# A change to a kernel

A Trainium2 kernel in Tile. Each change is traced through the code before it is run; then its result is given, and at the end why.

## The inputs

From the reference program:

~~~python
D_MODEL = 2048
BATCH = 1
SEQ = 512
DEPTH = 1
CHUNK = 64
N_MIXERS = 2
EPS = 1e-6
SSM_EXPAND = 2
D_INNER = SSM_EXPAND * D_MODEL
SSM_HEADDIM = 64
SSM_HEADS = D_INNER // SSM_HEADDIM
SSM_GROUPS = 8
SSM_HEADS_PER_GROUP = SSM_HEADS // SSM_GROUPS
SSM_STATE = 128
SSM_CONV = 4
SSD_CHUNK = CHUNK
CONV_DIM = D_INNER + 2 * SSM_GROUPS * SSM_STATE
SSM_IN = D_INNER + CONV_DIM + SSM_HEADS
DT_MIN = 1e-3
DT_MAX = 1e-1
POOL_EXPAND = 2
D_POOL = POOL_EXPAND * D_MODEL
POOL_WINDOWS = (2, 4, 8, 16)
POOL_GROUPS = len(POOL_WINDOWS)
POOL_GROUP_DIM = D_POOL // POOL_GROUPS
kernel_name = "hybrid_ssd_multiscale_pool_trunk"
_drawn_inputs = setup_inputs
def setup_inputs(seed: int = 0) -> dict:
    key = jax.random.key(seed)
    ks = jax.random.split(key, 20)
    n_a = (DEPTH + N_MIXERS - 1) // N_MIXERS
    n_b = DEPTH // N_MIXERS
    f32 = jnp.float32
    x = jax.random.normal(ks[0], (BATCH, SEQ, D_MODEL), f32)
    ln_g = 1.0 + 0.05 * jax.random.normal(ks[1], (DEPTH, D_MODEL), f32)
    final_g = 1.0 + 0.05 * jax.random.normal(ks[2], (D_MODEL,), f32)
    ssm_w_in = jax.random.normal(ks[3], (n_a, D_MODEL, SSM_IN), f32) * D_MODEL ** -0.5
    ssm_conv_w = jax.random.normal(ks[4], (n_a, SSM_CONV, CONV_DIM), f32) * SSM_CONV ** -0.5
    ssm_conv_b = 0.01 * jax.random.normal(ks[5], (n_a, CONV_DIM), f32)
    u_dt = jax.random.uniform(ks[6], (n_a, SSM_HEADS), f32)
    dt0 = jnp.exp(u_dt * (np.log(DT_MAX) - np.log(DT_MIN)) + np.log(DT_MIN))
    ssm_dt_bias = dt0 + jnp.log(-jnp.expm1(-dt0))
    ssm_a_log = jnp.log(jax.random.uniform(ks[7], (n_a, SSM_HEADS), f32, 1.0, 16.0))
    ssm_d = 1.0 + 0.1 * jax.random.normal(ks[8], (n_a, SSM_HEADS), f32)
    ssm_norm_g = 1.0 + 0.05 * jax.random.normal(ks[9], (n_a, D_INNER), f32)
    ssm_w_out = jax.random.normal(ks[10], (n_a, D_INNER, D_MODEL), f32) * D_INNER ** -0.5
    pool_w_in = jax.random.normal(ks[11], (n_b, D_MODEL, 2 * D_POOL), f32) * D_MODEL ** -0.5
    pool_w_group = jax.random.normal(ks[12], (n_b, POOL_GROUPS, POOL_GROUP_DIM, POOL_GROUP_DIM), f32) * POOL_GROUP_DIM ** -0.5
    pool_scale = 1.0 + 0.1 * jax.random.normal(ks[13], (n_b, D_POOL), f32)
    pool_w_out = jax.random.normal(ks[14], (n_b, D_POOL, D_MODEL), f32) * D_POOL ** -0.5
    return {"x": x, "ln_g": ln_g, "final_g": final_g,
            "ssm_w_in": ssm_w_in, "ssm_conv_w": ssm_conv_w, "ssm_conv_b": ssm_conv_b,
            "ssm_dt_bias": ssm_dt_bias, "ssm_a_log": ssm_a_log, "ssm_d": ssm_d,
            "ssm_norm_g": ssm_norm_g, "ssm_w_out": ssm_w_out,
            "pool_w_in": pool_w_in, "pool_w_group": pool_w_group,
            "pool_scale": pool_scale, "pool_w_out": pool_w_out}
def setup_inputs(seed=0):
    import zlib
    import numpy as np
    out = dict(_drawn_inputs(seed))
    spreads = {}
    factors = {'ssm_conv_b': 5.767}
    for name, (base, spread) in spreads.items():
        noise = np.random.default_rng([zlib.crc32(name.encode()), seed]).standard_normal(out[name].shape)
        drawn = base * np.exp(spread * noise) if base else spread * noise
        out[name] = __import__('jax').numpy.asarray(drawn.astype(out[name].dtype))
    for name, factor in factors.items():
        out[name] = (out[name] * factor).astype(out[name].dtype)
    return out
~~~

## The kernel

This version passes the check below.

~~~python
from contextlib import ExitStack
import numpy as np
import concourse.bass as bass
import concourse.tile as tile
from concourse import mybir
from concourse._compat import with_exitstack
from concourse.masks import make_identity
F32 = mybir.dt.float32
F32R = mybir.dt.float32r
AF = mybir.ActivationFunctionType
ALU = mybir.AluOpType
MANUAL = {mybir.EngineType.PE, mybir.EngineType.SP, mybir.EngineType.Pool}
P = 128
L = 512
DM = 2048
KT = DM // P
DI = 4096
G = 8
H = 64
HD = 64
NC = L // P
UPG = 4
NU = G * UPG
EPS = 1e-6
KH = KT // 2
LH = L // 2
@with_exitstack
def mamba_layer(ctx: ExitStack, tc: tile.TileContext, d: dict, out: bass.AP):
    nc = tc.nc
    V, S, T, Q = nc.vector, nc.scalar, nc.tensor, nc.gpsimd
    sl = slice(None)
    ctx.enter_context(tc.manual_schedule(engines=MANUAL))
    urgent = tc.high_priority
    const = ctx.enter_context(tc.tile_pool(name="const", bufs=1))
    wp = ctx.enter_context(tc.tile_pool(name="wp", bufs=3))
    dram = ctx.enter_context(tc.tile_pool(name="dram", bufs=1, space=bass.MemoryType.DRAM))
    def psum(name, bufs):
        return tc.tile_pool(name=name, bufs=bufs, space=bass.MemoryType.PSUM)
    ps_mm = ctx.enter_context(psum("ps_mm", 2))
    ph1 = ExitStack()
    sp = ph1.enter_context(tc.tile_pool(name="ssd", bufs=1))
    edge = ctx.enter_context(tc.tile_pool(name="edge", bufs=1, side="right"))
    edge.tile([P, 8], F32, name="edge")
    phx = ExitStack()
    xp = phx.enter_context(tc.tile_pool(name="xhat", bufs=1, side="right"))
    ps_q = ph1.enter_context(psum("ps_q", 1))
    ps_s = ph1.enter_context(psum("ps_s", 2))
    ps_tr = ph1.enter_context(psum("ps_tr", 1))
    ps_yd = ph1.enter_context(psum("ps_yd", 1))
    ps_yo = ph1.enter_context(psum("ps_yo", 1))
    lng = const.tile([P, KT], F32, name="lng")
    S.dma_start(lng, d["lng"])
    one = const.tile([P, 1], F32, name="one")
    V.memset(one, 1.0)
    S.activation(one, one, AF.Identity)
    par = const.tile([P, 48 * 5 + 2 * NU], F32, name="par")
    convw = par[:, 0:192].rearrange("p (t k) -> p t k", k=4)
    convb = par[:, 192:240]
    dskip = par[:, 240:240 + NU]
    ng = par[:, 240 + NU:240 + 2 * NU]
    dab = const.tile([P, 2 * H], F32, name="dab")
    dtb, expa = dab[:, 0:H], dab[:, H:2 * H]
    RB = {"ra": 3, "rb": 1, "rc": 2}
    def load_piece(src, shape, name="ra"):
        raw = wp.tile(shape, F32, name=name, bufs=RB[name])
        nc.sync.dma_start(raw, src)
        return raw
    def split_piece(raw, shape, pool, names=("hi", "lo"), bufs=None):
        hi = pool.tile(shape, F32R, name=names[0], bufs=bufs)
        lo = pool.tile(shape, F32R, name=names[1], bufs=bufs)
        S.copy(out=hi, in_=raw)
        V.tensor_tensor(out=lo, in0=raw, in1=hi, op=ALU.subtract)
        return hi, lo
    def rsqrt_small(dst, ssq, pool, n, width, tag, bufs=1):
        v = pool.tile([P, width], F32, name=f"{tag}_v", bufs=bufs)
        V.tensor_scalar(out=v, in0=ssq, scalar1=1.0 / n, scalar2=EPS, op0=ALU.mult, op1=ALU.add)
        r = pool.tile([P, width], F32, name=f"{tag}_r", bufs=bufs)
        S.activation(r, v, AF.Sqrt)
        V.reciprocal(r, r)
        t = pool.tile([P, width], F32, name=f"{tag}_t", bufs=bufs)
        V.tensor_tensor(out=t, in0=r, in1=r, op=ALU.mult)
        V.tensor_tensor(out=t, in0=t, in1=v, op=ALU.mult)
        V.tensor_scalar(out=t, in0=t, scalar1=-0.5, scalar2=1.5, op0=ALU.mult, op1=ALU.add)
        V.tensor_tensor(out=dst, in0=r, in1=t, op=ALU.mult)
    yscr = [dram.tile([P, UPG, L], F32, name=f"yscr{g}") for g in range(G)]
    cscr = dram.tile([H, L], F32, name="cscr")
    escr = dram.tile([H, 2 * P], F32, name="escr")
    NPL = 8
    seq = [(("B", 0), ("C", 0))]
    for u in range(NU):
        if u % UPG == 2 and u + 2 < NU:
            seq.append((("B", u // UPG + 1), ("C", u // UPG + 1)))
        seq.append((("x", u), ("z", u)))
    plain = [s for pair in (seq[0], seq[1], seq[2], seq[3]) for s in pair]
    quads = [pair if pair[0][0] == "B" else pair[::-1] for pair in seq[NPL // 2:]]
    tile_of = {"z": 0, "x": 32, "B": 64, "C": 72}
    QS = 28
    at = {s: i * KT for i, s in enumerate(plain)}
    for i, pair in enumerate(quads):
        for s in pair:
            at[s] = NPL * KT + i * QS
    END = NPL * KT + len(quads) * QS
    WSH = [P, 8, P]
    OSH = [P, 2, L]
    def every(*pairs):
        return [(s, pairs) for s in range(4)]
    blocks = [[(0, (0,))] + every(0, 1)[1:] + [(0, (1, 2))] + every(2)[1:], (2, 3), every(3, 12), (4, 5),
              every(13), every(14, 15)]
    wo_order = [(p, s) for blk in blocks[:-1] if type(blk) is list for s, pairs in blk for p in pairs]
    def n_pieces(blk):
        return sum(len(pairs) for _, pairs in blk) if type(blk) is list else 0
    QSH = [P, 4, LH]
    base = [END]
    for i, blk in enumerate(blocks):
        late = 4 if i == 0 or type(blocks[i - 1]) is tuple else 0
        base.append(base[-1] + (4 * QS if type(blk) is tuple else 8 * n_pieces(blk) + late))
    def wo_src(p, s):
        return d["wo"][p // 2, s, :, p % 2 * 2:p % 2 * 2 + 2, :]
    pieces = {}
    opieces = {}
    rtag = ("ra", "ra", "rb", "rc")
    def w_half(s, half):
        kind, i = s
        return d["wi"][tile_of[kind] + i, :, half * 8:half * 8 + 8, :]
    def get_piece(n):
        if n < 2 * NPL and n not in pieces:
            pieces[n] = split_piece(load_piece(w_half(plain[n // 2], n % 2), WSH, rtag[n % 4]), WSH, wp)
    def get_out(n, name="ra"):
        if n < len(wo_order) and n not in opieces:
            opieces[n] = split_piece(load_piece(wo_src(*wo_order[n]), OSH, name), OSH,
                                     *((op, ("oh", "ol")) if n % 4 == 3 else (wp,)))
    xh = xp.tile([P, KT, L], F32R, name="xh")
    xl = xp.tile([P, KT, L], F32R, name="xl")
    SSH = [P, 4, LH]
    xr = sp.tile([P, L + 48], F32, name="xr")
    def load_x(k2):
        raw = xp.tile([P, 2, L], F32, name=f"s{k2}")
        n = 2 if k2 else 1
        for j in range(0, 2, n):
            nc.sync.dma_start(raw[:, j:j + n, :], d["xT"][:, 2 * k2 + j:2 * k2 + j + n, :])
        return raw
    def split_x(k2, raw):
        for j in range(2):
            k = 2 * k2 + j
            S.activation(xh[:, k, :], raw[:, j, :], AF.Identity, scale=lng[:, k:k + 1])
            V.scalar_tensor_tensor(out=xl[:, k, :], in0=raw[:, j, :], scalar=lng[:, k:k + 1],
                                   in1=xh[:, k, :].bitcast(F32), op0=ALU.mult, op1=ALU.subtract)
    sx = const.tile([P, L], F32, name="sx")
    ssq = const.tile([P, 2 * NC], F32, name="ssq")
    def square_x(i):
        raw = xp.tile([P, DM // 2], F32, name=f"s{8 + i % 4}")
        nc.sync.dma_start(raw, d["x"][i // 2 * P:(i // 2 + 1) * P, (i % 2) * (DM // 2):(i % 2 + 1) * (DM // 2)])
        S.activation(raw, raw, AF.Square, accum_out=ssq[:, i:i + 1])
    def mm_k(ps, w, k8, k):
        hi, lo = w
        for n, (a, b) in enumerate(((hi, xh), (hi, xl), (lo, xh))):
            for c in (slice(0, LH), slice(LH, L)):
                T.matmul(ps[:, c], a[:, k8, :], b[:, k, c], start=k == 0 and n == 0 and c.start == 0,
                         stop=k == KT - 1 and n == 2 and c.stop == L, skip_group_check=True)
    ps_bc = [ps_yo.tile([P, L], F32, name="yo"), ps_yd.tile([P, L], F32, name="yd")]
    w0, raws, xraw, dts = {}, {}, {}, {}
    def bc_raw(t, half):
        raws[t, half] = wp.tile(WSH, F32, name=rtag[2 * half + t], bufs=RB[rtag[2 * half + t]])
        names, bufs = (("h1h", "h1l"), 1) if t and half else (("hi", "lo"), None)
        w0[t, half] = [wp.tile(WSH, F32R, name=n, bufs=bufs) for n in names]
    def bc_load(t, half, c):
        nc.sync.dma_start(raws[t, half][:, c, :], w_half(plain[t], half)[:, c, :])
    def bc_split(t, half, c):
        raw, (hi, lo) = raws[t, half], w0[t, half]
        S.copy(out=hi[:, c, :], in_=raw[:, c, :])
        V.tensor_tensor(out=lo[:, c, :], in0=raw[:, c, :], in1=hi[:, c, :], op=ALU.subtract)
    q0, q1 = slice(0, 4), slice(4, 8)
    for t in range(2):
        bc_raw(t, 0)
    bc_load(0, 0, q0)
    xraw[0] = load_x(0)
    bc_load(1, 0, q0)
    xraw[1] = load_x(1)
    bc_load(0, 0, q1)
    bc_load(1, 0, q1)
    xraw[2] = load_x(2)
    for k in range(KT):
        if k == 0:
            bc_split(0, 0, q0)
            split_x(0, xraw[0])
            bc_split(1, 0, q0)
        elif k % 2 == 0:
            split_x(k // 2, xraw[k // 2])
        if k >= 8:
            square_x(k - 8)
        if k == 2:
            for t in range(2):
                bc_split(t, 0, q1)
            xraw[3] = load_x(3)
        if k == 4:
            for t in range(2):
                bc_raw(t, 1)
                bc_load(t, 1, sl)
                if t == 0:
                    xraw[4] = load_x(4)
            xraw[5] = load_x(5)
        if k == 6:
            for t in range(2):
                bc_split(t, 1, q0)
            xraw[6] = load_x(6)
            xraw[7] = load_x(7)
        if k == 8:
            for t in range(2):
                bc_split(t, 1, q1)
        if k == 10:
            nc.sync.dma_start(par, d["par"])
            get_piece(4)
            wd = xp.tile([P, KT, HD], F32, name="s0")
            nc.sync.dma_start(wd, d["wdt"])
            nc.sync.dma_start(dab, d["dab"].partition_broadcast(P))
        if k == 12:
            get_piece(5)
        for t in range(2):
            mm_k(ps_bc[t], w0[t, k // 8], k % 8, k)
    ident = const.tile([P, P], F32, name="ident")
    make_identity(nc, ident)
    mask = const.tile([P, 3, P], F32, name="mask")
    Q.memset(mask, 1.0)
    for i in (0, 1):
        Q.affine_select(out=mask[:, i, :], in_=mask[:, i, :], compare_op=ALU.is_ge, fill=0.0, base=0,
                        pattern=[[1, P]], channel_multiplier=-1)
    tri = mask[:, 0, :]
    ones = const.tile([P, P], F32, name="ones")
    Q.memset(ones, 1.0)
    Q.memset(xr[:, 0:3], 0.0)
    rtok = const.tile([P, NC], F32, name="rtok")
    rbc = const.tile([P, L], F32, name="rbc")
    def x_norm():
        st4 = const.tile([P, NC], F32, name="st4")
        V.tensor_tensor(out=st4, in0=ssq[:, 0::2], in1=ssq[:, 1::2], op=ALU.add)
        rsqrt_small(rtok, st4, const, DM, NC, "rx")
        diag = sp.tile([P, NC, P], F32, name="z", bufs=2)
        for c in range(NC):
            V.tensor_scalar(out=diag[:, c, :], in0=ident, scalar1=rtok[:, c:c + 1], scalar2=None, op0=ALU.mult)
        def rest():
            prb = ps_tr.tile([P, L], F32, name="tr")
            for c in range(NC):
                T.matmul(prb[:, c * P:(c + 1) * P], ones, diag[:, c, :], start=True, stop=True)
            V.tensor_copy(out=rbc, in_=prb)
        return rest
    dt = const.tile([P, NC, H], F32, name="dt")
    cs = const.tile([P, NC, H], F32, name="cs")
    nwl = const.tile([P, NC, H], F32, name="nwl")
    win = const.tile([P, 2, H], F32, name="win")
    dts["raw"] = wd
    def dt_load():
        wd = dts["raw"]
        wa = [sp.tile([P, KT // 2, P], F32R, name=n) for n in ("csb", "m")]
        for i in range(2):
            c = slice(i * 8, i * 8 + 8)
            S.copy(out=wa[i][:, :, 0:H], in_=wd[:, c, :])
            V.tensor_tensor(out=wa[i][:, :, H:P], in0=wd[:, c, :], in1=wa[i][:, :, 0:H], op=ALU.subtract)
        dts["w"] = wa
    def dt_mm():
        ps = ps_tr.tile([P, L], F32, name="tr")
        for k in range(KT):
            w = dts["w"][k // 8][:, k % 8, :]
            T.matmul(ps, w, xh[:, k, :], start=k == 0, stop=False)
            T.matmul(ps, w, xl[:, k, :], start=False, stop=k == KT - 1)
        dr = sp.tile([P, L], F32, name="sn")
        with urgent():
            V.tensor_tensor(out=dr, in0=ps, in1=rbc, op=ALU.mult)
        dts["r"] = dr
    def dt_softplus():
        pt = ps_tr.tile([P, NC, P], F32, name="tr")
        for c in range(NC):
            T.transpose(pt[:, c, :], dts["r"][:, c * P:(c + 1) * P], ident)
        t0 = sp.tile([P, NC, H], F32, name="z", bufs=2)
        t1 = sp.tile([P, NC, H], F32, name="bt", bufs=2)
        t2 = sp.tile([P, NC, H], F32, name="z", bufs=2)
        with urgent():
            V.tensor_tensor(out=t0, in0=pt[:, :, 0:H], in1=dtb.unsqueeze(1).to_broadcast([P, NC, H]), op=ALU.add)
            V.tensor_tensor(out=t0, in0=pt[:, :, H:P], in1=t0, op=ALU.add)
        V.scalar_tensor_tensor(out=t1, in0=t0, scalar=-1.0, in1=t0, op0=ALU.mult, op1=ALU.max)
        S.activation(t1, t1, AF.Exp, scale=-1.0)
        V.tensor_scalar(out=t2, in0=t1, scalar1=2.0, scalar2=None, op0=ALU.add)
        V.reciprocal(t2, t2)
        V.tensor_tensor(out=t1, in0=t1, in1=t2, op=ALU.mult)
        V.tensor_tensor(out=t2, in0=t1, in1=t1, op=ALU.mult)
        q = sp.tile([P, NC, H], F32, name="bt", bufs=2)
        V.tensor_scalar(out=q, in0=t2, scalar1=1.0 / 17, scalar2=None, op0=ALU.mult)
        for n in (15, 13, 11, 9, 7, 5, 3):
            V.scalar_tensor_tensor(out=q, in0=q, scalar=1.0 / n, in1=t2, op0=ALU.add, op1=ALU.mult)
        V.scalar_tensor_tensor(out=q, in0=q, scalar=1.0, in1=t1, op0=ALU.add, op1=ALU.mult)
        V.tensor_scalar(out=t0, in0=t0, scalar1=0.0, scalar2=None, op0=ALU.max)
        V.scalar_tensor_tensor(out=dt, in0=q, scalar=2.0, in1=t0, op0=ALU.mult, op1=ALU.add)
        S.activation(expa, expa, AF.Exp)
        V.scalar_tensor_tensor(out=t1, in0=dt, scalar=-1.0, in1=expa.unsqueeze(1).to_broadcast([P, NC, H]),
                               op0=ALU.mult, op1=ALU.mult)
        dts["a"] = t1
    def dt_cumul():
        pc = ps_tr.tile([P, NC, H], F32, name="tr")
        T.matmul(pc, tri, dts["a"], start=True, stop=True)
        with urgent():
            V.tensor_copy(out=cs, in_=pc)
    def dt_sums():
        pl = ps_tr.tile([P, NC, H], F32, name="tr")
        T.matmul(pl, ones, dts["a"], start=True, stop=True)
        with urgent():
            V.tensor_tensor(out=nwl, in0=pl, in1=cs, op=ALU.subtract)
            V.tensor_tensor(out=win[:, 0, :], in0=nwl[:, 0, :], in1=pl[:, 1, :], op=ALU.add)
        V.tensor_copy(out=win[:, 1, :], in_=nwl[:, 1, :])
        S.activation(win, win, AF.Exp)
    def dt_spread():
        pct = ps_tr.tile([H, NC, P], F32, name="tr")
        for c in range(NC):
            T.transpose(pct[:, c, :], cs[:, c, :], ident)
        cst = sp.tile([H, NC, P], F32, name="sn")
        with urgent():
            V.tensor_copy(out=cst, in_=pct)
        nc.sync.dma_start(cscr, cst.rearrange("h c l -> h (c l)"))
        ec = sp.tile([H, 2, P], F32, name="m")
        S.activation(ec[:, 0, :], cst[:, 2, :], AF.Exp)
        S.activation(ec[:, 1, :], cst[:, 3, :], AF.Exp, bias=cst[:, 2, P - 1:P])
        nc.sync.dma_start(escr, ec.rearrange("h c l -> h (c l)"))
    def conv_silu(t, name):
        ca = sp.tile([P, L], F32, name=name, bufs=2)
        V.tensor_scalar(out=ca, in0=xr[:, 3:L + 3], scalar1=convw[:, t, 3:4], scalar2=convb[:, t:t + 1],
                        op0=ALU.mult, op1=ALU.add)
        for k in range(3):
            V.scalar_tensor_tensor(out=ca, in0=xr[:, k:k + L], scalar=convw[:, t, k:k + 1], in1=ca,
                                   op0=ALU.mult, op1=ALU.add)
        with urgent():
            S.activation(ca, ca, AF.Silu)
        return ca
    def normed(ps):
        V.tensor_tensor(out=xr[:, 3:L + 3], in0=ps, in1=rbc, op=ALU.mult)
    def split(src, shape, name, bufs=1):
        hi = sp.tile(shape, F32R, name=name + "h", bufs=bufs)
        lo = sp.tile(shape, F32R, name=name + "l", bufs=bufs)
        S.copy(out=hi, in_=src)
        V.tensor_tensor(out=lo, in0=src, in1=hi, op=ALU.subtract)
        return hi, lo
    gr = [dict() for _ in range(G)]
    un = [dict() for _ in range(NU)]
    def g_b(g):
        gr[g]["B"] = conv_silu(32 + g, "bc")
    def g_bt(g):
        pbt = ps_tr.tile([P, 2, P], F32, name="tr")
        for c in range(2):
            T.transpose(pbt[:, c, :], gr[g]["B"][:, c * P:(c + 1) * P], ident)
        Bt = sp.tile([P, 2, P], F32, name="bt", bufs=2)
        with urgent():
            S.copy(out=Bt, in_=pbt)
        gr[g]["Bt"] = Bt
    def g_c(g):
        gr[g]["C"] = conv_silu(40 + g, "bc")
        gr[g]["Cs"] = split(gr[g]["C"][:, LH:L], [P, LH], "cst", 2)
    def g_cb(g, i):
        if i == 0:
            gr[g]["cbm"] = sp.tile([P, 2, 3, P], F32, name="cbm")
        B, C = gr[g]["B"], gr[g]["C"]
        pcb = (ps_yo if i else ps_yd).tile([P, 3, P], F32, name="yo" if i else "yd")
        s0 = slice(i * 2 * P, i * 2 * P + P)
        s1 = slice(i * 2 * P + P, (i + 1) * 2 * P)
        T.matmul(pcb[:, 0::2, :], B[:, s0], C[:, i * 2 * P:(i + 1) * 2 * P], start=True, stop=True)
        T.matmul(pcb[:, 1, :], B[:, s1], C[:, s1], start=True, stop=True)
        with urgent():
            V.tensor_tensor(out=gr[g]["cbm"][:, i], in0=pcb, in1=mask, op=ALU.mult)
    def u_load(u):
        csb = sp.tile([P, 2, L], F32, name="csb")
        nc.sync.dma_start(csb, cscr[2 * u:2 * u + 2, :].partition_broadcast(P))
        ecs = sp.tile([P, 2 * P], F32, name="ecs", bufs=3)
        for hh in range(2):
            nc.sync.dma_start(ecs[hh * HD:hh * HD + HD, :], escr[2 * u + hh, :].partition_broadcast(HD))
        un[u]["csb"], un[u]["ecs"] = csb, ecs
    def u_decay(u):
        csb, h0, cbm = un[u]["csb"], 2 * u, gr[u // UPG]["cbm"]
        m = sp.tile([P, 2, 6, P], F32, name="m")
        for i in range(2):
            for hh in range(2):
                h = h0 + hh
                la = csb[:, hh, i * 2 * P:i * 2 * P + P]
                lb = csb[:, hh, i * 2 * P + P:(i + 1) * 2 * P]
                S.activation(m[:, i, hh, :], la, AF.Relu, scale=-1.0, bias=cs[:, 2 * i, h:h + 1])
                S.activation(m[:, i, 2 + hh, :], lb, AF.Relu, scale=-1.0, bias=cs[:, 2 * i + 1, h:h + 1])
                S.activation(m[:, i, 4 + hh, :], lb, AF.Exp, bias=nwl[:, 2 * i, h:h + 1])
        S.activation(m[:, :, 0:4, :], m[:, :, 0:4, :], AF.Exp, scale=-1.0)
        m6 = m.rearrange("p c (b h) l -> p (c b) h l", h=2)
        V.tensor_tensor(out=m6, in0=m6, op=ALU.mult,
                        in1=cbm.rearrange("p c b l -> p (c b) l").unsqueeze(2).to_broadcast([P, 6, 2, P]))
        un[u]["m"] = m
    def u_x(u):
        un[u]["xs"] = conv_silu(u, "xs")
    def u_xt(u):
        xs, h0 = un[u]["xs"], 2 * u
        pt = ps_tr.tile([P, NC, 2, HD], F32, name="tr")
        for c in range(NC):
            T.transpose(pt[:, c], xs[:, c * P:(c + 1) * P], ident)
        xd = sp.tile([P, NC, 2, HD], F32, name="xd")
        with urgent():
            V.tensor_tensor(out=xd, in0=pt, in1=dt[:, :, h0:h0 + 2].unsqueeze(3).to_broadcast([P, NC, 2, HD]),
                            op=ALU.mult)
        xw = sp.tile([P, 2, 2, HD], F32, name="xw")
        V.tensor_tensor(out=xw, in0=xd[:, 0:2],
                        in1=win[:, :, h0:h0 + 2].unsqueeze(3).to_broadcast([P, 2, 2, HD]), op=ALU.mult)
        un[u]["xd"], un[u]["xw"] = xd, xw
    def u_state(u):
        pyo = ps_yo.tile([P, 3, P], F32, name="yo")
        Bt, xw = gr[u // UPG]["Bt"], un[u]["xw"]
        for c in range(2):
            T.matmul(pyo[:, 2, :], Bt[:, c, :], xw[:, c].rearrange("p h d -> p (h d)"), start=c == 0, stop=c == 1)
        if u == 0:
            sp.tile([P, 16], F32, name="gap")
        with urgent():
            un[u]["sts"] = split(pyo[:, 2, :], [P, P], "sts")
        un[u]["pyo"] = pyo
    def u_yd(u):
        pyd = ps_yd.tile([P, 2, 2 * P], F32, name="yd")
        xs, x, m = un[u]["xs"], un[u]["xd"], un[u]["m"]
        for i in range(2):
            for hh in range(2):
                r = slice(hh * HD, hh * HD + HD)
                T.matmul(pyd[r, i, :], x[:, 2 * i, hh, :], m[:, i, hh::4, :],
                         start=i == 0, stop=False, skip_group_check=True)
            for hh in range(2):
                r = slice(hh * HD, hh * HD + HD)
                T.matmul(pyd[r, i, P:2 * P], x[:, 2 * i + 1, hh, :], m[:, i, 2 + hh, :],
                         start=False, stop=i == 1, skip_group_check=True)
        y = xs
        V.scalar_tensor_tensor(out=y, in0=xs, scalar=dskip[:, u:u + 1], in1=pyd.rearrange("p c l -> p (c l)"),
                               op0=ALU.mult, op1=ALU.add)
        un[u]["y"], un[u]["pyd"] = y, pyd.rearrange("p c l -> p (c l)")
    def u_yo(u):
        y, ecs, z = un[u]["y"], un[u]["ecs"], un[u]["z"]
        pyo = un[u]["pyo"].rearrange("p b l -> p (b l)")[:, 0:2 * P]
        (ah, al), (bh, bl) = un[u]["sts"], gr[u // UPG]["Cs"]
        T.matmul(pyo, ah, bh, start=True, stop=False)
        T.matmul(pyo, ah, bl, start=False, stop=False)
        T.matmul(pyo, al, bh, start=False, stop=True)
        V.tensor_tensor(out=ecs, in0=pyo, in1=ecs, op=ALU.mult)
        V.tensor_tensor(out=y[:, 2 * P:L], in0=y[:, 2 * P:L], in1=ecs, op=ALU.add)
        V.tensor_tensor(out=z, in0=y, in1=z, op=ALU.mult)
        nc.sync.dma_start(yscr[u // UPG][:, u % UPG, :], z)
        if u == 0:
            S.activation(sx, z, AF.Square)
        else:
            y2 = un[u]["pyd"]
            S.activation(y2, z, AF.Square)
            V.tensor_tensor(out=sx, in0=sx, in1=y2, op=ALU.add)
    lo_, hi_ = slice(0, LH), slice(LH, L)
    form = {}
    def x_forms(g, j):
        k = 4 * g + 2 * j
        n1, n2 = [(sp if n in ("csb", "m") else wp).tile([P, 2, L], F32, name=n, bufs=1)
                  for n in (("csb", "m"), ("h1h", "h1l"))[j]]
        for n, k0 in ((n1, k), (n2, KH + k)):
            nc.sync.dma_start(n, d["xT"][:, k0:k0 + 2, :])
            for i in range(2):
                S.activation(n[:, i, :], n[:, i, :], AF.Identity, scale=lng[:, k0 + i:k0 + i + 1])
        if j == 0:
            for f, s in ((1, 0), (2, 4), (4, 8)):
                form[f, g] = [xp.tile(SSH, F32R, name=f"s{s + 2 * g + i}") for i in range(2)]
        jj = slice(2 * j, 2 * j + 2)
        t = wp.tile([P, 2, 2, LH], F32, name="rc", bufs=2)
        t1, t2 = t[:, 0], t[:, 1]
        def put(f, t):
            hi, lo = [x[:, jj, :] for x in form[f, g]]
            S.copy(out=hi, in_=t)
            V.tensor_tensor(out=lo, in0=t, in1=hi, op=ALU.subtract)
        V.tensor_tensor(out=t1, in0=n2[:, :, hi_], in1=n1[:, :, hi_], op=ALU.subtract)
        V.scalar_tensor_tensor(out=t2, in0=t1, scalar=-1.0, in1=n1[:, :, lo_], op0=ALU.mult, op1=ALU.subtract)
        put(1, t1)
        V.scalar_tensor_tensor(out=t1, in0=t2, scalar=-1.0, in1=n2[:, :, lo_], op0=ALU.mult, op1=ALU.subtract)
        put(2, t2)
        put(4, t1)
    def x_form3(j):
        kk = slice(2 * j, 2 * j + 2)
        h, lo = xh[:, kk, hi_], xl[:, kk, hi_]
        t = xr[:, 3:L + 3].rearrange("p (k l) -> p k l", k=2)
        V.tensor_tensor(out=t, in0=xh[:, kk, lo_], in1=h, op=ALU.subtract)
        V.tensor_tensor(out=t, in0=t, in1=xl[:, kk, lo_], op=ALU.add)
        V.tensor_tensor(out=t, in0=t, in1=lo, op=ALU.subtract)
        S.copy(out=h, in_=t)
        V.tensor_tensor(out=lo, in0=t, in1=h, op=ALU.subtract)
    def q_src(n, half, tile_):
        if n < len(quads):
            return w_half(quads[n][tile_], half), WSH
        i, s = divmod(n - len(quads), 4)
        return d["wq"][oquads[i][half], s, tile_], QSH
    def q_split(n, f, own=False):
        raw = qs[n][f]
        with urgent() if n >= len(quads) else ExitStack():
            qs[n, f] = split_piece(raw, WSH if n < len(quads) else QSH, wp, *((("h1h", "h1l"), 1) if own else ()))
    def q_load(n, f, half, tile_, name):
        qs.setdefault(n, {})[f] = load_piece(*q_src(n, half, tile_), name)
    def q_fetch(n, f, old, half, tile_):
        raw = qs[n][old]
        nc.gpsimd.dma_start(raw, q_src(n, half, tile_)[0], accum_op=ALU.add)
        qs[n][f] = raw
    def q_add(n, f, old, other):
        raw = qs[n][old]
        V.tensor_tensor(out=raw, in0=raw, in1=qs[n][other], op=ALU.add)
        qs[n][f] = raw
    qs = {}
    oquads = [blk for blk in blocks if type(blk) is tuple]
    def q_events(n, b, last, e=0, t1=0, lone=False):
        for o, f, a in ((-38 - e, q_load, ("R11", 0, 0, "ra")), (-23 - e, q_split, ("R11", True)),
                        (-23 - e, q_fetch, ("T1", "R11", 0, 1)), (-3 - e // 2 - t1, q_split, ("T1",)),
                        (-12 - e // 2, q_load, ("R22", 1, 1, "rc")), (1 - e // 2, q_add, ("T2", "T1", "R22")),
                        *(((5, q_split, ("R22",)), (9, q_split, ("T2",))) if lone else
                          ((5, q_split, ("T2",)), (9, q_split, ("R22",)))),
                        (-8, q_load, ("R21", 1, 0, "rc")), (12, q_add, ("T4", "T2", "R21")),
                        (13, q_split, ("R21",)),
                        (-7, q_load, ("R12", 0, 1, "rb")), (-7, q_fetch, ("T3", "R12", 1, 1)),
                        (17, q_split, ("T3",)), (23 if last else 29, q_split, ("T4",))):
            add(b + o, f, n, *a)
    def operand(f, k):
        if f in (1, 2, 4):
            return [x[:, k % 4, :] for x in form[f, k // 4]]
        k0, tt = {11: (0, lo_), 3: (0, hi_), 12: (KH, lo_), 22: (KH, hi_)}[f]
        return [x[:, k0 + k, tt] for x in (xh, xl)]
    def product(ps, w, f, first, step):
        for k in range(KH):
            if k % 2 == 0:
                run(step + k // 2)
            hi, lo = w()
            ah, al = operand(f, k)
            T.matmul(ps, hi[:, k, :], ah, start=first and k == 0, stop=False, skip_group_check=True)
            T.matmul(ps, hi[:, k, :], al, start=False, stop=False, skip_group_check=True)
            T.matmul(ps, lo[:, k, :], ah, start=False, stop=k == KH - 1, skip_group_check=True)
    def gate(u, ps, first=False):
        z = sp.tile([P, L], F32, name="z", bufs=2)
        with urgent() if first else ExitStack():
            V.tensor_tensor(out=z, in0=ps, in1=rbc, op=ALU.mult)
        S.activation(z, z, AF.Silu)
        un[u]["z"] = z
    def pair(n, prev):
        b = NPL * KT + n * QS
        (kp, ip), (kq, iq) = quads[n]
        s_, r_ = ps_s.tile([P, L], F32, name="S")[:, lo_], ps_q.tile([P, LH], F32, name="R")
        sn = sp.tile([P, 2, LH], F32, name="sn")
        zq = xr[:, 3:L + 3]
        W = lambda f: lambda: qs[n, f]
        A = ps_mm.tile([P, L], F32, name="mm")
        def first(step):
            product(s_, W("R11"), 11, True, step)
            with urgent():
                S.copy(out=A[:, lo_], in_=s_)
        def second(step):
            product(r_, W("T1"), 1, True, step)
            with urgent():
                S.copy(out=sn[:, 1, :], in_=r_)
        if prev:
            first(b)
            second(b + 4)
            prev(b + 8)
        else:
            second(b)
            first(b + 4)
            for i in range(8, 12):
                run(b + i)
        def third(step):
            product(r_, W("R22"), 4, False, step)
        def fourth(step):
            product(s_, W("T2"), 2, False, step)
            with urgent():
                S.copy(out=sn[:, 0, :], in_=s_)
        for f, step in zip((fourth, third) if prev else (third, fourth), (b + 12, b + 16)):
            f(step)
        with urgent():
            V.tensor_tensor(out=zq[:, lo_], in0=r_, in1=sn[:, 0, :], op=ALU.add)
        product(A[:, lo_], W("R21"), 12, False, b + 20)
        product(s_, W("T3"), 3, False, b + 24)
        with urgent():
            V.tensor_tensor(out=zq[:, hi_], in0=s_, in1=sn[:, 1, :], op=ALU.add)
            S.copy(out=A[:, hi_], in_=s_)
        V.scalar_tensor_tensor(out=zq, in0=zq, scalar=-1.0, in1=rbc, op0=ALU.mult, op1=ALU.mult)
        (g_c if kq == "C" else u_x)(iq)
        def last(step):
            product(A[:, hi_], W("T4"), 22, False, step)
            if kp == "B":
                with urgent():
                    normed(A)
                g_b(ip)
            else:
                gate(ip, A, True)
            qs.pop(n)
        return last
    ev = {}
    def add(step, f, *a):
        ev.setdefault(step, []).append((f, a))
    for g in range(1, G):
        for i in range(2):
            add(at["x", 4 * g] + 34, g_cb, g, i)
        add(at["x", 4 * g] + 34, g_bt, g)
    steps = {0: [66, 71, 63, 75, 87, 92], 1: [56, 65, 50, 68, 86, 92], NU - 1: [36, 46, 44, 65, 65, 71]}
    for u in range(NU):
        w = steps.get(u, [42, 54, 44, 72, 72, 78])
        for f in (3, 4, 5, 0, 2, 1):
            add(at["x", u] + w[f], (u_load, u_decay, u_xt, u_state, u_yd, u_yo)[f], u)
    for n in range(len(quads)):
        q_events(n, NPL * KT + n * QS, n == len(quads) - 1, 0 if n else 14, lone=not n)
    for i in range(4):
        add(49 + 7 * i, x_forms, i // 2, i % 2)
        add(114 + 4 * i, x_form3, i)
    def run(step):
        for f, a in ev.pop(step, ()):
            f(*a)
    def finish(n, ps):
        kind, i = plain[n]
        if kind == "z":
            gate(i, ps)
        else:
            normed(ps)
            {"B": g_b, "C": g_c, "x": u_x}[kind](i)
    def split_y(yr, k, h, lo):
        S.activation(h, yr, AF.Identity, scale=ng[:, k:k + 1])
        V.scalar_tensor_tensor(out=lo, in0=yr, scalar=ng[:, k:k + 1], in1=h.bitcast(F32), op0=ALU.mult,
                               op1=ALU.subtract)
    YB = {0: "h1", 1: "ya", 2: "yb", 3: "ya", 12: "yb", 13: "ya", 14: "yb", 15: "yc"}
    def load_y(p):
        n = YB[p]
        pool = wp if n == "h1" else op if n == "ya" else fp
        early = p in (0, 2)
        yr = (wp if early else op).tile([P, 2, L], F32, name="ra" if early else "yr", bufs=RB["ra"] if early else 2)
        nc.sync.dma_start(yr, yscr[p // 2][:, p % 2 * 2:p % 2 * 2 + 2, :])
        h, lo = [pool.tile([P, 2, L], F32R, name=n + c, bufs=1) for c in "hl"]
        for j in range(2):
            split_y(yr[:, j, :], 2 * p + j, h[:, j, :], lo[:, j, :])
        ys[p] = h, lo
    ys = {}
    add(END - QS + 8, load_y, 0)
    add(END - 9, get_out, 0, "rc")
    add(END - 4, get_out, 1, "rb")
    b0 = 2 * KT
    st = {}
    def norm_a():
        with urgent():
            st["rest"] = x_norm()
    def norm_b():
        with urgent():
            st["rest"]()
        finish(0, ps_bc[0])
        finish(1, ps_bc[1])
        finish(2, st["x0"])
    add(b0 + 3, dt_load)
    add(b0 + 10, norm_a)
    add(b0 + 16, norm_b)
    add(b0 + 18, dt_mm)
    add(b0 + 44, g_bt, 0)
    add(b0 + 26, dt_softplus)
    add(b0 + 37, g_cb, 0, 0)
    add(b0 + 37, g_cb, 0, 1)
    add(b0 + 59, dt_cumul)
    add(b0 + 62, dt_sums)
    add(b0 + 64, dt_spread)
    for n in range(2, NPL):
        ps = None
        for k in range(KT):
            if k % 8 == 0:
                get_piece(2 * n + k // 8 + 2)
            run(n * KT + k)
            if ps is None:
                ps = (ps_mm.tile([P, L], F32, name="mm") if n % 2 == 0 else
                      ps_s.tile([P, L], F32, name="S"))
            mm_k(ps, pieces[2 * n + k // 8], k % 8, k)
            if k % 8 == 7:
                del pieces[2 * n + k // 8]
        if n == 2:
            st["x0"] = ps
        else:
            finish(n, ps)
    prev = None
    for n in range(len(quads)):
        prev = pair(n, prev)
    step = END
    yform = {}
    yraw = {}
    def y_fetch(i, j):
        yraw[i, j] = n1, n2 = [op.tile([P, 2, L], F32, name="yr", bufs=2) for _ in range(2)]
        for n, g in zip((n1, n2), oquads[i]):
            nc.sync.dma_start(n, yscr[g][:, 2 * j:2 * j + 2, :])
            for k in range(2):
                kk = 4 * g + 2 * j + k
                S.activation(n[:, k, :], n[:, k, :], AF.Identity, scale=ng[:, kk:kk + 1])
    def y_forms(i, j):
        n1, n2 = yraw.pop((i, j))
        if j == 0:
            if i == 0:
                op.tile([P, 16], F32, name="gap")
            for f in YF:
                yform[i, f] = [op.tile(QSH, F32R, name=f"f{f}{c}") for c in "hl"]
            if i == 0:
                op.tile([P, 32], F32, name="gap1")
        jj = slice(2 * j, 2 * j + 2)
        t = fp.tile([P, 2, 2, LH], F32, name="yt")
        t1, t2 = t[:, 0], t[:, 1]
        def put(f, t):
            hi, lo = [x[:, jj, :] for x in yform[i, f]]
            S.copy(out=hi, in_=t)
            V.tensor_tensor(out=lo, in0=t, in1=hi, op=ALU.subtract)
        put(11, n1[:, :, lo_])
        V.tensor_tensor(out=t1, in0=n2[:, :, hi_], in1=n1[:, :, hi_], op=ALU.subtract)
        put(1, t1)
        V.scalar_tensor_tensor(out=t2, in0=t1, scalar=-1.0, in1=n1[:, :, lo_], op0=ALU.mult, op1=ALU.subtract)
        V.tensor_tensor(out=n1[:, :, hi_], in0=n1[:, :, lo_], in1=n1[:, :, hi_], op=ALU.subtract)
        V.scalar_tensor_tensor(out=t1, in0=t2, scalar=-1.0, in1=n2[:, :, lo_], op0=ALU.mult, op1=ALU.subtract)
        put(4, t1)
        put(2, t2)
        put(12, n2[:, :, lo_])
        put(3, n1[:, :, hi_])
        put(22, n2[:, :, hi_])
    YF = (11, 1, 4, 2, 12, 3, 22)
    def oproduct(ps, i, w, f, first, step):
        yh, yl = yform[i, f]
        for t in range(2):
            tt = slice(t * P, (t + 1) * P)
            for k in range(4):
                if k % 2 == 0:
                    run(step + 2 * t + k // 2)
                hi, lo = w()
                st, en = first and t == 0 and k == 0, k == 3
                T.matmul(ps[:, t, :], yh[:, k, tt], hi[:, k, :], start=st, stop=False, skip_group_check=True)
                T.matmul(ps[:, t, :], yl[:, k, tt], hi[:, k, :], start=False, stop=False, skip_group_check=True)
                T.matmul(ps[:, t, :], yh[:, k, tt], lo[:, k, :], start=False, stop=en, skip_group_check=True)
    def opair(i, s, b, prev):
        n = len(quads) + 4 * i + s
        s_, r_ = [ps_o.tile([P, 2, LH], F32, name="mm") for _ in range(2)]
        W = lambda f: lambda: qs[n, f]
        c = [slice(s * L + h * LH, s * L + h * LH + LH) for h in range(2)]
        p0, p1 = acc[:, 0:2, c[0]], acc[:, 2:4, c[0]]
        q0, q1 = acc[:, 0:2, c[1]], acc[:, 2:4, c[1]]
        A0 = ps_mm.tile([P, 2, LH], F32, name="mm")
        def first(step):
            oproduct(s_, i, W("R11"), 11, True, step)
            with urgent():
                S.copy(out=A0, in_=s_)
        def second(step):
            oproduct(r_, i, W("T1"), 1, True, step)
            with urgent():
                V.tensor_tensor(out=q1, in0=q1, in1=r_, op=ALU.subtract)
        if prev:
            first(b)
            second(b + 4)
            prev(b + 8)
        else:
            second(b)
            first(b + 4)
            for k in range(8, 12):
                run(b + k)
        def third(step):
            oproduct(r_, i, W("R22"), 4, False, step)
            V.tensor_tensor(out=q0, in0=q0, in1=r_, op=ALU.subtract)
        def fourth(step):
            oproduct(s_, i, W("T2"), 2, False, step)
            with urgent():
                V.tensor_tensor(out=q0, in0=q0, in1=s_, op=ALU.subtract)
        for f, at_ in zip((fourth, third) if prev else (third, fourth), (b + 12, b + 16)):
            f(at_)
        oproduct(A0, i, W("R21"), 12, False, b + 20)
        V.tensor_tensor(out=p0, in0=p0, in1=A0, op=ALU.add)
        oproduct(s_, i, W("T3"), 3, False, b + 24)
        A1 = ps_mm.tile([P, 2, LH], F32, name="mm")
        with urgent():
            S.copy(out=A1, in_=s_)
        V.tensor_tensor(out=q1, in0=q1, in1=s_, op=ALU.subtract)
        def last(step):
            oproduct(A1, i, W("T4"), 22, False, step)
            V.tensor_tensor(out=p1, in0=p1, in1=A1, op=ALU.add)
            qs.pop(n)
        return last
    def mm_o(ps, w, y, t, first, last):
        tt = slice(t * P, (t + 1) * P)
        for k in range(2):
            hi, lo, yh, yl = w[0][:, k, :], w[1][:, k, :], y[0][:, k, tt], y[1][:, k, tt]
            T.matmul(ps, yh, hi, start=first and k == 0, stop=False)
            T.matmul(ps, yh, lo, start=False, stop=False)
            T.matmul(ps, yl, hi, start=False, stop=last and k == 1)
    def y_norm():
        pssq = ps_tr.tile([P, L], F32, name="tr")
        for c in range(NC):
            T.matmul(pssq[:, c:c + 1], sx[:, c * P:(c + 1) * P], ones[:, 0:1], start=True, stop=True)
        rsqrt_small(ry, pssq[:, 0:NC], const, DI, NC, "ry")
        V.tensor_scalar(out=rms, in0=pssq[:, 0:NC], scalar1=1.0 / DI, scalar2=EPS, op0=ALU.mult, op1=ALU.add)
        V.tensor_tensor(out=rms, in0=rms, in1=ry, op=ALU.mult)
    ry = const.tile([P, NC], F32, name="ry")
    rms = const.tile([P, NC], F32, name="rms")
    add(max(ev) + 8, y_norm)
    wlast = []
    def residual(t, s):
        xt = fp.tile([P, L], F32, name="xt", bufs=2)
        nc.sync.dma_start(xt, d["x"][t * P:(t + 1) * P, s * L:(s + 1) * L])
        a = acc[:, t, s * L:(s + 1) * L]
        V.scalar_tensor_tensor(out=a, in0=xt, scalar=rms[:, t:t + 1], in1=a, op0=ALU.mult, op1=ALU.add)
    def last_piece(i):
        raw = load_piece(wo_src(14 + i % 2, i // 2), OSH)
        hi, lo = [op.tile(OSH, F32R, name=f"f{YF[i]}{c}" if i < 7 else "o" + c) for c in "hl"]
        S.copy(out=hi, in_=raw)
        V.tensor_tensor(out=lo, in0=raw, in1=hi, op=ALU.subtract)
        wlast.append((hi, lo))
    m = 0
    for i, blk in enumerate(blocks):
        if type(blk) is tuple:
            for s in range(4):
                q_events(len(quads) + 4 * m + s, base[i] + s * QS, s == 3, 0, 3 if s == 0 else 0, s == 0)
            for j in range(2):
                add(base[i] - ((50, 32), (54, 32))[m][j], y_fetch, m, j)
                add(base[i] - ((39, 24), (47, 24))[m][j], y_forms, m, j)
            m += 1
    sb = [i for i, blk in enumerate(blocks) if type(blk) is tuple]
    for i in range(16):
        add(base[sb[0]] + 4 + 16 * i, residual, i % 4, i // 4)
    for st, p in ((base[1] + 80, 3), (base[1] + 90, 12), (base[3] + 60, 13),
                  (base[3] + 80, 14), (base[4] + 8, 15)):
        add(st, load_y, p)
    for i in range(7):
        add(base[4] - QS + 5 + 5 * i, last_piece, i)
    for i in sb:
        n0 = sum(n_pieces(b) for b in blocks[:i])
        add(base[i + 1] - 9, get_out, n0, "rc")
        add(base[i + 1] - 4, get_out, n0 + 1, "rb")
    first = [ps_s.tile([P, L], F32, name="S"), ps_mm.tile([P, L], F32, name="mm")]
    for t in range(2):
        for k in range(2):
            run(step)
            step += 1
        mm_o(first[t], opieces[0], ys[0], t, True, True)
    prev(step)
    prev = None
    step += 4
    phx.close()
    op = ctx.enter_context(tc.tile_pool(name="op", bufs=1, side="right"))
    acc = op.tile([P, NC, DM], F32, name="acc")
    ps_o = None
    fp = None
    n0 = 0
    m = 0
    for kb, blk in enumerate(blocks[:-1]):
        if type(blk) is tuple:
            assert step == base[kb], (step, base[kb])
            for s in range(4):
                prev = opair(m, s, step, prev)
                step += QS
            m += 1
            continue
        end = n0 + n_pieces(blk) + (n_pieces(blocks[kb + 1]) if kb + 2 < len(blocks) else 0)
        for s, pairs in blk:
            ps = [None] * NC
            for p in pairs:
                for n in range(n0 + 1, min(n0 + 4, end)):
                    get_out(n)
                if kb == 0 and n0 == 0:
                    load_y(1)
                for t in range(NC):
                    if p == pairs[0]:
                        ps[t] = first.pop(0) if first else (ps_o or (ps_s, ps_mm)[t % 2]).tile(
                            [P, L], F32, name="mm" if ps_o or t % 2 else "S")
                    if kb or n0 or t > 1:
                        for k in range(2):
                            run(step)
                            step += 1
                        mm_o(ps[t], opieces[n0], ys[p], t, p == pairs[0], p == pairs[-1])
                    if p == pairs[-1]:
                        a = acc[:, t, s * L:(s + 1) * L]
                        with urgent():
                            if kb == 0 and 0 in pairs:
                                S.copy(out=a, in_=ps[t])
                            else:
                                V.tensor_tensor(out=a, in0=ps[t], in1=a, op=ALU.add)
                    if prev and t > 0:
                        prev(step)
                        step += 4
                        prev = None
                del opieces[n0]
                n0 += 1
                if n0 == 7:
                    ph1.close()
                    ps_o = ctx.enter_context(psum("ps_o", 6))
                    fp = ctx.enter_context(tc.tile_pool(name="fp", bufs=1))
                    load_y(2)
                    fg = fp.tile([P, DM], F32, name="fg")
                    nc.sync.dma_start(fg, d["fg"].partition_broadcast(P))
    assert not ev, ev
    last_piece(7)
    for t in range(NC):
        ss = fp.tile([P, 4], F32, name="ss", bufs=2)
        for s in range(4):
            ps = ps_o.tile([P, L], F32, name="mm")
            for i in range(2):
                mm_o(ps, wlast[2 * s + i], ys[14 + i], t, i == 0, i == 1)
            a = acc[:, t, s * L:(s + 1) * L]
            V.tensor_tensor(out=a, in0=ps, in1=a, op=ALU.add)
            sq = fp.tile([P, L], F32, name="sq", bufs=2)
            S.activation(sq, a, AF.Square, scale=ry[:, t:t + 1], accum_out=ss[:, s:s + 1])
            V.tensor_tensor(out=acc[:, max(t - 1, 0), s * L:(s + 1) * L], in0=a, in1=fg[:, s * L:(s + 1) * L],
                            op=ALU.mult)
        xg = acc[:, max(t - 1, 0), :]
        s1 = fp.tile([P, 1], F32, name="s1", bufs=2)
        V.tensor_reduce(out=s1, in_=ss, axis=mybir.AxisListType.X, op=ALU.add)
        ro = fp.tile([P, 1], F32, name="ro", bufs=2)
        rsqrt_small(ro, s1, fp, DM, 1, "ro", 2)
        V.tensor_tensor(out=ro, in0=ro, in1=ry[:, t:t + 1], op=ALU.mult)
        n = 2 if t < NC - 1 else 4
        for i in range(n):
            c = slice(i * (DM // n), (i + 1) * (DM // n))
            if i < n - 1:
                V.tensor_scalar(out=xg[:, c], in0=xg[:, c], scalar1=ro, scalar2=None, op0=ALU.mult)
            else:
                S.activation(xg[:, c], xg[:, c], AF.Identity, scale=ro)
            (nc.sync, nc.scalar)[i // (n - 1)].dma_start(out[t * P:(t + 1) * P, c], xg[:, c])
def layout(x, ln_g, final_g, w_in, conv_w, conv_b, dt_bias, a_log, dsk, norm_g, w_out):
    c = np.ascontiguousarray
    w = w_in[0]
    return {
        "x": c(x[0]),
        "xT": c(x[0].T.reshape(KT, P, L).transpose(1, 0, 2)),
        "lng": c(ln_g[0].reshape(KT, P).T),
        "fg": c(final_g),
        "wi": c(w[:, :10240].reshape(KT, P, 80, P).transpose(2, 1, 0, 3)),
        "wdt": c(w[:, 10240:].reshape(KT, P, H).transpose(1, 0, 2)),
        "par": c(np.concatenate([conv_w[0].reshape(4, 48, P).transpose(2, 1, 0).reshape(P, 192),
                                 conv_b[0].reshape(48, P).T, np.repeat(dsk[0], HD).reshape(NU, P).T,
                                 norm_g[0].reshape(NU, P).T], axis=1)),
        "dab": c(np.concatenate([dt_bias[0], a_log[0]])),
        "wq": c(w_out[0].reshape(G, 4, P, 4, 2, L // 2).transpose(0, 3, 4, 2, 1, 5)),
        "wo": c(w_out[0].reshape(G, 4, P, 4, L).transpose(0, 3, 2, 1, 4)),
    }
def kernel(x, ln_g, final_g, ssm_w_in, ssm_conv_w, ssm_conv_b, ssm_dt_bias, ssm_a_log, ssm_d,
           ssm_norm_g, ssm_w_out, **unused):
    import concourse.bacc as bacc
    from concourse.bass_utils import run_bass_kernel_spmd
    arrays = layout(*[np.asarray(a) for a in (x, ln_g, final_g, ssm_w_in, ssm_conv_w, ssm_conv_b,
                                              ssm_dt_bias, ssm_a_log, ssm_d, ssm_norm_g, ssm_w_out)])
    nc = bacc.Bacc("TRN2", target_bir_lowering=False, num_devices=1, dynamic_dma_scratch_size=1024)
    d = {n: nc.dram_tensor(f"in_{n}", a.shape, mybir.dt.from_np(a.dtype), kind="ExternalInput").ap()
         for n, a in arrays.items()}
    out = nc.dram_tensor("out", (L, DM), F32, kind="ExternalOutput").ap()
    with tile.TileContext(nc) as tc:
        mamba_layer(tc, d, out)
    r = run_bass_kernel_spmd(nc, [{f"in_{n}": a for n, a in arrays.items()}], core_ids=[0])
    return r.results[0]["out"].reshape(1, L, DM)
~~~

## The check

Each version is built for the chip and then run in the instruction-level simulator with its race detector on. The run must end, and the outputs must be finite and agree with the reference within bounds. A version can fail by a data race, a semaphore race, a deadlock, NaN or inf, wrong values, a read of memory that it has not written, or a refusal by the build. The simulator fills memory that was never written with NaN and refuses most reads of bytes that still belong to an earlier tile. Tile gives a tile its slot at its first write; tiles of one tag take their slots in the order in which the code first writes them, while other ready work may be reordered; a deadlock over slots is found when the kernel is built. The race detector takes semaphore waits and drains, with what follows from them, as order. Queue order serves between TensorE's matmuls and transposes, except in the row-tile case below; on another engine it does not order a compute instruction's write after an earlier compute instruction's read, whatever the distance. It also counts as data races, when nothing orders them, two engines on one PSUM bank and 32-partition quadrant, reads included; two matmuls from different row tiles of one tiling mode into one bank and quadrant; and two Pool instructions in which different Q7 cores both read or both write the same 16 partitions, the cores being counted from each operand's start partition. A wait on an engine's compute instruction covers its earlier compute instructions. Most reads of SBUF or PSUM bytes last written under another tensor's name are refused, padding included.

## Change 1, to the kernel above

~~~diff
--- before.py
+++ after.py
@@ -118,16 +118,22 @@
         return d["wo"][p // 2, s, :, p % 2 * 2:p % 2 * 2 + 2, :]
     pieces = {}
     opieces = {}
+    oraw = {}
     rtag = ("ra", "ra", "rb", "rc")
     def w_half(s, half):
         kind, i = s
         return d["wi"][tile_of[kind] + i, :, half * 8:half * 8 + 8, :]
     def get_piece(n):
         if n < 2 * NPL and n not in pieces:
-            pieces[n] = split_piece(load_piece(w_half(plain[n // 2], n % 2), WSH, rtag[n % 4]), WSH, wp)
+            raw = load_piece(w_half(plain[n // 2], n % 2), WSH, rtag[n % 4])
+            with urgent():
+                pieces[n] = split_piece(raw, WSH, wp)
+    def out_load(n, name):
+        oraw[n] = load_piece(wo_src(*wo_order[n]), OSH, name)
     def get_out(n, name="ra"):
         if n < len(wo_order) and n not in opieces:
-            opieces[n] = split_piece(load_piece(wo_src(*wo_order[n]), OSH, name), OSH,
+            raw = oraw.pop(n) if n in oraw else load_piece(wo_src(*wo_order[n]), OSH, name)
+            opieces[n] = split_piece(raw, OSH,
                                      *((op, ("oh", "ol")) if n % 4 == 3 else (wp,)))
     xh = xp.tile([P, KT, L], F32R, name="xh")
     xl = xp.tile([P, KT, L], F32R, name="xl")
@@ -535,7 +541,7 @@
         (kp, ip), (kq, iq) = quads[n]
         s_, r_ = ps_s.tile([P, L], F32, name="S")[:, lo_], ps_q.tile([P, LH], F32, name="R")
         sn = sp.tile([P, 2, LH], F32, name="sn")
-        zq = xr[:, 3:L + 3]
+        zq = sn.rearrange("p h l -> p (h l)") if n == 0 else xr[:, 3:L + 3]
         W = lambda f: lambda: qs[n, f]
         A = ps_mm.tile([P, L], F32, name="mm")
         def first(step):
@@ -570,7 +576,7 @@
         with urgent():
             V.tensor_tensor(out=zq[:, hi_], in0=s_, in1=sn[:, 1, :], op=ALU.add)
             S.copy(out=A[:, hi_], in_=s_)
-        V.scalar_tensor_tensor(out=zq, in0=zq, scalar=-1.0, in1=rbc, op0=ALU.mult, op1=ALU.mult)
+        V.scalar_tensor_tensor(out=xr[:, 3:L + 3], in0=zq, scalar=-1.0, in1=rbc, op0=ALU.mult, op1=ALU.mult)
         (g_c if kq == "C" else u_x)(iq)
         def last(step):
             product(A[:, hi_], W("T4"), 22, False, step)
@@ -589,9 +595,9 @@
         for i in range(2):
             add(at["x", 4 * g] + 34, g_cb, g, i)
         add(at["x", 4 * g] + 34, g_bt, g)
-    steps = {0: [66, 71, 63, 75, 87, 92], 1: [56, 65, 50, 68, 86, 92], NU - 1: [36, 46, 44, 65, 65, 71]}
+    steps = {0: [66, 71, 63, 104, 104, 114], 1: [56, 76, 72, 108, 108, 114], NU - 1: [36, 46, 44, 65, 65, 71]}
     for u in range(NU):
-        w = steps.get(u, [42, 54, 44, 72, 72, 78])
+        w = steps.get(u, [12 if u > 2 and u % UPG == 2 else 42, 54, 44, 72, 72, 78])
         for f in (3, 4, 5, 0, 2, 1):
             add(at["x", u] + w[f], (u_load, u_decay, u_xt, u_state, u_yd, u_yo)[f], u)
     for n in range(len(quads)):
@@ -627,7 +633,8 @@
     ys = {}
     add(END - QS + 8, load_y, 0)
     add(END - 9, get_out, 0, "rc")
-    add(END - 4, get_out, 1, "rb")
+    add(END - 7, out_load, 1, "rb")
+    add(END - 4, get_out, 1)
     b0 = 2 * KT
     st = {}
     def norm_a():
~~~

### Trace

1. The hunks, in order:
   - `oraw` is added. `get_piece` loads, then splits under `urgent()`. `out_load` loads a raw piece and `get_out` takes it from `oraw` (tags ra, rb, rc, hi, lo).
   - In `pair`, `zq` becomes the flattened `sn` for n == 0 (tag sn, one slot).
   - The scaling writes `xr[:, 3:L + 3]` instead of `zq`.
   - `steps` for u = 0 and 1 moves state, yd, yo, and for u = 1 also xt and decay (tags xd, xw, m, z, xs, PSUM yo, yd). The default `u_load` offset becomes 12 when `u > 2 and u % UPG == 2` (tags csb, ecs).
   - Raw piece 1 is loaded at END-7 and split at END-4 (tag rb, one slot).

2. Splits under `urgent()`. Only priority changes. The tile() calls for hi and lo keep their code order, and the reads still follow the load by data dependence. This alters no allocation order.

3. `oraw`. At END-7 `out_load(1, "rb")` sets `oraw[1]`. At END-4 `get_out(1)` finds it and pops it, so `load_piece` is not called. Is the rb slot free at END-7? The last quad starts at END-28. Its R12/T3 raw is in rb and is split last by `(17, q_split, ("T3",))`, at END-11. The next rb load after END is for a later output quad. Closed by the T3 split.

4. `zq` on `sn` for n == 0. `prev` is None, so `second` writes `sn[:, 1]`, then `fourth` writes `sn[:, 0]`. After that `zq[:, lo_]` = r_ + sn[:, 0], element on the same element, and `zq[:, hi_]` = s_ + sn[:, 1] likewise. Both halves are written before they are read, and each VectorE instruction has one PSUM input. The scaling reads sn and rbc and writes 512 columns of xr, where `u_x(2)` reads them. The earlier tenants of tag sn are dr at step 50 and cst at step 96, both before step 128. The values match the old form.

5. Does the move of u = 0 and 1 break a slot? x0 is at 32 and x1 at 64.
   - u = 0: xt 95, load 98, decay 103, state and yd 136, yo 146.
   - u = 1: load 120, xt 136, decay 140, state and yd 172, yo 178.
   - u = 2 (at 128): load 170, xt 172, decay 182, state and yd 200, yo 206.

   Tags xd and xw: xt(1) shares step 136 with state(0) and yd(0), but the events of u = 0 were added first, so the readers precede. At 172, u = 1 again precedes u = 2. Tag m: yd(0) at 136 precedes decay(1) at 140, and yd(1) at 172 precedes decay(2) at 182. Tag csb: decay(0) 103 < load(1) 120, and decay(1) 140 < load(2) 170. PSUM yo: 136–146, 172–178, then 200.

6. Tags z and xs, two slots each. xs2 is written by `u_x(2)` at the end of quad 0, near 156, and xs0 is finished at 146. xs3 comes near 184, and xs1 ends at 178. z2 comes from `last` in quad 1, after step 164, and z0 ends at 146. These fit.

7. The load offset of 12, first trip u = 6. `seq` puts the (B2, C2) pair before u = 6, because 6 + 2 < 32. Each quad is 28 steps, so x6 = x5 + 56. load(6) is at x5 + 68, and decay(5) at x5 + 54 has already read the single csb slot. load(5), at x5 + 42, also comes first. For ecs, units 4, 5 and 6 use three slots. Fine for u = 6. The same spacing holds for 10, 14, 18, 22 and 26, each of which has a B/C pair in front.

8. The last trip, u = 30. 30 % 4 == 2, so the offset is 12, and 30 is not a key of `steps` (NU-1 is 31). But `if u % UPG == 2 and u + 2 < NU` gives 32 < 32, which is false. No B/C pair precedes it: seven such pairs cover groups 1 to 7, the last at u = 26. Hence x30 = x29 + 28. In terms of x29 = b:
   - load(30) at b + 28 + 12 = b + 40
   - load(29) at b + 42
   - decay(29) at b + 54
   - decay(30) at b + 28 + 54 = b + 82

   So the load of unit 30 precedes the load of unit 29 in code. `pair` calls `run` on steps 12 to 15 of that quad inside the fourth product, so b + 40 and b + 42 do run in this order.

9. Can the order sort itself out? `csb = sp.tile([P, 2, L], F32, name="csb")` has pool bufs = 1. csb(30) is first written first and takes the slot once decay(28) (b + 26) is done. csb(29) can be written only when csb(30) is released, that is after the readers in `u_decay(30)`, the activations on `la` and `lb`. Those activations write `m = sp.tile([P, 2, 6, P], F32, name="m")`, also one slot. Tag m is first written in code order, so m(29) precedes m(30), and m(30) also needs m(29) freed by yd(29). m(29) is written by `u_decay(29)`, which reads csb(29).

10. The cycle is therefore: DMA of csb(29) → release of csb(30) → decay(30) → slot of m(30) → m(29) written and released → decay(29) → DMA of csb(29). ScalarE is not in `MANUAL`, but reordering ScalarE work cannot help, since the m slot itself blocks decay(30). SP is in `MANUAL`, so its two loads keep their code order as well. No printed line gives csb or m a second slot. The suspicion follows through to a failure.

11. Is there any earlier refusal? The operands in the changed lines keep dtypes and memories already legal for their engines, and no pool grows. `assert not ev` sees every event consumed, since the moved steps all lie inside steps that are run.

12. Weighing: the other changes close by step order. The slot cycle at units 29 and 30 is certain on every schedule and is met while slots are assigned in the build, before any value is computed. The forecast is a deadlock, caused by applying the early load to u = 30, where the B/C quad that would make room for it is absent.

Verdict before the run: it deadlocks (chance of passing: 3 in 100).

### Result

The version deadlocked.

~~~text
DeadlockException: Deadlock detected!
Tile csb_10958 (needed by I-10959, InstDMACopy from kernel.py::373) is waiting for a slot of tag 'csb' (without tag= or offset=, a tile's tag is its name) of pool 'ssd' (bufs=1); all of that tag's slots are held by csb_10936.
Tile z_11222 (needed by I-11223, InstTensorTensor from kernel.py::536) is waiting for a slot of tag 'z' (without tag= or offset=, a tile's tag is its name) of pool 'ssd' (bufs=2); all of that tag's slots are held by z_10650, z_10933.
If the tiles on a line above must be live at the same time, raise bufs= for their tag or give some of them another tag.
  line 941, in kernel: with tile.TileContext(nc) as tc:
~~~

## Trying a fix

Steps 8 to 10 found this: csb_10936 is unit 30's tile, csb_10958 unit 29's. Line z follows: unit 28's store of `z` in `u_yo` queues on SP behind the stuck csb load. Offset 12 must apply only where a B/C pair precedes, so not to u = 30.

~~~diff
--- before.py
+++ after.py
@@ -598,5 +598,5 @@
     steps = {0: [66, 71, 63, 104, 104, 114], 1: [56, 76, 72, 108, 108, 114], NU - 1: [36, 46, 44, 65, 65, 71]}
     for u in range(NU):
-        w = steps.get(u, [12 if u > 2 and u % UPG == 2 else 42, 54, 44, 72, 72, 78])
+        w = steps.get(u, [12 if 2 < u < NU - 2 and u % UPG == 2 else 42, 54, 44, 72, 72, 78])
         for f in (3, 4, 5, 0, 2, 1):
             add(at["x", u] + w[f], (u_load, u_decay, u_xt, u_state, u_yd, u_yo)[f], u)
~~~

Unit 30 loads at x29 + 70 again, after decay(29) at x29 + 54, and decay(30) at x29 + 82 precedes load(31) at x29 + 92, so csb changes hands in order. Units 6 to 26 keep the early load. No space or count is added. What remains is a second fault hidden by the refused build, in the moved steps of units 0 and 1 or the raw piece in rb; their step order shows none. Chance of passing: 90 in 100.

The patched version passed the check.

The run confirms that keeping the offset of 12 away from u = 30 removes the slot deadlock; the patched version was not run on a chip. The patch cures the fault in the order of the schedule, with no slot and no wait added. It gives up the early load of unit 30 alone; units 6, 10, 14, 18, 22 and 26 keep it.

## Why change 1 failed

The rule is the check's: tiles of one tag are first written in code order, so with one slot the readers of the load that comes first in code must be able to finish without the next load. Before the change the default offset of 42 kept this at every trip: load(30) stood at x29 + 70, after decay(29) at x29 + 54.

On a chip. The build stops while the instructions are being ordered, so no program exists and nothing reaches a chip.

The trace in hindsight. Steps 8 to 10 decided the case and hold: the missing B/C pair before u = 30, the inverted order of the two loads, and the cycle through the single `csb` and `m` slots. The message confirms the `csb` half; the `m` half rests on the code. The trace did not foresee the wait on `z`, which follows from the blocked SP queue. The patched version retains the edits of steps 2 to 5, so the check accepts those together.

To carry over. When a schedule offset is made conditional on the unit index, test it at each index that meets the condition, above all the last, where the extra block it relies on may be missing, and compare the resulting step with the neighbouring unit's use of the same one-slot tag.
